# A change to a kernel

A Trainium2 kernel in raw Bass. Each change is traced through the code before it is run; then its result is given, and at the end why.

## The inputs

From the reference program:

~~~python
D_MODEL = 1024
BATCH = 1
SEQ = 1024
DEPTH = 1
ATT_HEADS = 8
ATT_KV_HEADS = 2
ATT_HEAD_DIM = 64
ATT_GROUP = ATT_HEADS // ATT_KV_HEADS
WINDOW = 128
ATT_BLOCK = 128
RET_HEADS = 4
RET_KEY_DIM = 128
RET_VAL_DIM = 256
RET_CHUNK = 128
D_FF = -(-8 * D_MODEL // (3 * 256)) * 256
EPS = 1e-6
ATT_Q_W = ATT_HEADS * ATT_HEAD_DIM
ATT_KV_W = ATT_KV_HEADS * ATT_HEAD_DIM
RET_QK_W = RET_HEADS * RET_KEY_DIM
RET_V_W = RET_HEADS * RET_VAL_DIM
IN_WIDTHS = (ATT_Q_W, ATT_KV_W, ATT_KV_W, RET_QK_W, RET_QK_W, RET_V_W, RET_V_W, D_MODEL, D_MODEL)
D_IN = sum(IN_WIDTHS)
HEAD_DIM = 64
D_MIX = D_MODEL
D_ATTN = D_MIX // 2
D_SGU = D_MIX - D_ATTN
N_ATTN_HEADS = D_ATTN // HEAD_DIM
N_SGU_GROUPS = D_SGU // HEAD_DIM
SGU_GROUP_DIM = D_SGU // N_SGU_GROUPS
D_IN_PROJ = 3 * D_ATTN + 2 * D_SGU
DILATED_BRANCHES = ((128, 1), (512, 4), (2048, 16))
SGU_CHUNK = 128
D_FF_2 = 4 * D_MODEL
N_REL_BUCKETS = 32
REL_MAX_DISTANCE = 1024
RMS_EPS = 1e-6
LN_EPS = 1e-5
NEG_INF = -1e30
def setup_inputs(seed=0):
    out = dict(first_inputs(seed))
    for name, value in second_inputs(seed + 1).items():
        if name != "x":
            out[name + "_2"] = value
    return out
def setup_inputs(seed=0):
    import zlib
    import numpy as np
    out = dict(_drawn_inputs(seed))
    spreads = {}
    factors = {'norm_mix': 2.763,
     'att_sinks': 28.688,
     'ret_gn_gain': 6.773,
     'norm_ffn': 3.451,
     'sgu_ln_b_2': 5.431}
    for name, (base, spread) in spreads.items():
        noise = np.random.default_rng([zlib.crc32(name.encode()), seed]).standard_normal(out[name].shape)
        drawn = base * np.exp(spread * noise) if base else spread * noise
        out[name] = __import__('jax').numpy.asarray(drawn.astype(out[name].dtype))
    for name, factor in factors.items():
        out[name] = (out[name] * factor).astype(out[name].dtype)
    return out
~~~

## The kernel

This version passes the check below. Parts that the changes do not touch are left out, as marked.

~~~python
import math
import numpy as np
import concourse.bass as bass
import concourse.mybir as mybir
F32 = mybir.dt.float32
F32R = mybir.dt.float32r
ALU = mybir.AluOpType
ACT = mybir.ActivationFunctionType
AX = mybir.AxisListType
P = 128
S = 1024
D = 1024
NT = 8
# ... lines 14 to 42 left out
    def inc(self, name, key, by=1):
        self.now[name] = self.now.get(name, 0) + by
        assert not self.final or self.value[name, key] == self.now[name], (name, key)
        self.value[name, key] = self.now[name]
        return self.sem(name), by
    def at(self, name, key):
        assert not self.final or (name, key) in self.value, (name, key)
        return self.sem(name), self.value.get((name, key), 1)
# ... lines 51 to 61 left out
    def take(self, key, hold=False):
# ... lines 63 to 74 left out
    def at(self, key):
        return self.place.get(key, (0, 0))[0]
# ... lines 77 to 90 left out
    def then_inc(self, sem, by=1):
        return self
    def wait_ge(self, sem, value):
        return self
# ... lines 95 to 102 left out
    def wait_ge(self, sem, value):
        if value > self.seen.get(sem.name, 0):
            self.e.wait_ge(sem, value)
            self.seen[sem.name] = value
def build(nc, a, out):
# ... lines 108 to 116 left out
    def at(name, shape, kb, dt=F32):
        return nc.alloc_sbuf_tensor_at(name, shape, dt, offset=BASE + int(kb * KB))
# ... lines 119 to 124 left out
    X = at("X", [P, NT, D], B1)
# ... lines 126 to 158 left out
    XG = at("XG", [P, 2, D], 68)
    NG = at("NG", [P, 2, D], MI + 9.5)
# ... lines 161 to 168 left out
    SM = at("SM", [P, 256], MI + 0.5)
# ... lines 170 to 199 left out
    SS = [SM[:, 24 + i * 8:32 + i * 8] for i in range(3)]
    VV = [SM[:, 48 + i * 8:56 + i * 8] for i in range(3)]
# ... lines 202 to 221 left out
    PAIR = {}
# ... lines 223 to 229 left out
    def pair(lay, m, name, i0, i1):
        n = len(order)
        PAIR[lay, m] = len(ops)
# ... lines 233 to 310 left out
    def on_pool(i):
        kind, n, pos = ops[i]
        if kind == "u":
            return n % 2 == 0 or order[n][0] == "u_out2"
        return kind in ("B11", "B21")
    def lo_done(i):
        return c.at("w_lo_p" if on_pool(i) else "w_lo_v", i)
# ... lines 318 to 361 left out
    for lay, nb in ((1, FF1), (2, FF2 // 2)):
        BLOCKS[lay] = [(0, 0, 256), (1, 0, 256), (0, 256, 256), (1, 256, 256)] + [(m, 0, 512) for m in range(2, nb)]
    BACKS = [(q, j) for j in range(4) for q in TURN]
# ... lines 365 to 367 left out
    EARLY_SUMS = [PAIR[lay, m] for lay in (1, 2) for m in (0, 1)]
    SUMS_AT = {1: {8: (0, (0, 1, 2, 3)), 12: (1, (0, 1)), 14: (1, (2, 3))},
# ... lines 370 to 398 left out
    def d_out(q, b):
        return X[:, b + 4 * (q[0] == "2"), hs(int(q[1]) - 1)]
    def row_done(lay, tt):
        k = len(CHUNKS[lay]) - 1
        if tt < 4:
            return [bk.out(("pd", lay, k, "P3", tt))]
        return [bk.out(("pd", lay, k, "P4", tt - 4)), c.at("d_v", (lay, k, "22", tt - 4))]
# ... lines 406 to 433 left out
    BEHIND = {**blocks_of(1), **blocks_of(2)}
    def pe_program(e):
        w = Waits(e)
        bk.begin()
        def open_bank(key, hold=False):
# ... lines 439 to 442 left out
        def proj_t(key, n, half, h, l, nk=8, off=0):
# ... lines 444 to 453 left out
        def proj_n(key, us, tt, first, stride4=False, late=None):
# ... lines 455 to 563 left out
        for nh in range(2):
# ... lines 565 to 619 left out
        def turns(k, backs, n):
            for _ in range(n):
                turn(k, *backs.pop(0))
        backs = list(BACKS)
        for i, (nh, tt) in enumerate(OUTS):
            w.wait_ge(*c.at("mg_l", (7, tt // 4)))
            proj_n(("out", nh, tt), out_weights("u_out", i), tt, i % 4 == 0)
            turns(2, backs, AFTER_OUT.get(i, 0))
        def strassen(lay, k, backs):
            for m, c0, wd in BLOCKS[lay]:
                for x, (p, q) in enumerate(PROD):
                    key, i = (p, lay, m, c0), PAIR[lay, m] + x
                    b = open_bank(key)
                    w.wait_ge(*lo_done(i))
                    for j in range(c0 // P, (c0 + wd) // P):
                        w.wait_ge(*bk.out(("nb", k, q, j)))
                    wh, wl = half_slot(WH, i), half_slot(WL, i)
                    for kk in range(4):
                        e.matmul(PS[:, b, 0:wd], wl[:, blk(kk)], op_moving(q, kk, c0, wd, 0),
                                 start=(kk == 0), stop=False)
                        e.matmul(PS[:, b, 0:wd], wh[:, blk(kk)], op_moving(q, kk, c0, wd, 1), start=False, stop=False)
                        mm = e.matmul(PS[:, b, 0:wd], wh[:, blk(kk)], op_moving(q, kk, c0, wd, 0),
                                      start=False, stop=(kk == 3))
                    mm.then_inc(*bk.fill(key))
                    used(i, key)
                    if c0 == 0 and m in AFTER_PROD:
                        turns(k, backs, AFTER_PROD[m][x])
        def ffn_down(lay):
            last = len(STEPS[lay])
            for n, (k, p) in enumerate(STEPS[lay]):
                g = len(CHUNKS[lay][k])
                def part(i, b):
# ... lines 652 to 663 left out
                    elif b == 3 and n < last - 1:
# ... lines 665 to 678 left out
        strassen(1, 2, backs)
# ... lines 680 to 683 left out
        for tt in range(NT):
# ... lines 685 to 709 left out
        for tt in range(NT):
# ... lines 711 to 773 left out
        backs = list(BACKS)
        for i, (nh, tt) in enumerate(OUTS):
            w.wait_ge(*bk.out(("ot", n2 - 1)))
            proj_n(("o2", nh, tt), out_weights("u_out2", i), tt, i % 4 == 0,
                   late=f"sg_l{tt // 4}" if i < 2 else None)
            turns(4, backs, AFTER_OUT.get(i, 0))
        strassen(2, 4, backs)
        ffn_down(2)
    def act_program(e):
        w = Waits(e)
        n_split = [0]
        def split():
            i = n_split[0]
            n_split[0] += 1
            kind, n, pos = ops[i]
            for p in places(i):
                if p >= NHS:
                    w.wait_ge(*bk.full(LAST.get(p - NHS)))
            if kind[0] == "T":
                w.wait_ge(*c.at("w_t", i))
            elif kind == "u":
                w.wait_ge(*c.at(f"raw{n % NRAW}", n))
            else:
                r = n + (kind == "B22")
                w.wait_ge(*c.at(f"raw{r % NRAW}", r))
            dst, src = (whole_slot(WH, n), WRAW[:, n % NRAW, :]) if kind == "u" else (half_slot(WH, i), b_tile(kind, n))
            e.activation(dst, src, ACT.Copy).then_inc(*c.inc("w_hi", i))
        def feed(key):
            while n_split[0] < len(ops) and ready(n_split[0], key):
                split()
        def square(k, tt, acc, junk=None):
            if junk is None:
                e.activation(xn(tt), wide(X[:, tt, :]), ACT.Square,
                             accum_out=acc).then_inc(*c.inc("n_sq", (k, tt)))
            else:
                e.activation(junk, X[:, tt, :], ACT.Square, accum_out=acc).then_inc(*c.inc("n_sq", (k, tt)))
# ... lines 810 to 818 left out
        for tt in range(4):
            if tt >= 2:
                back(1, tt - 2)
                split()
            w.wait_ge(*c.at(f"x{tt}", 1))
            square(1, tt, SS[0][:, tt:tt + 1])
        for i, (j, lo, wd) in enumerate(OPEN):
            if i < 4:
                split()
# ... lines 828 to 836 left out
            if i < 4:
                w.wait_ge(*c.at(f"x{4 + i}", 1))
                square(1, 4 + i, SS[0][:, 4 + i:5 + i])
# ... lines 840 to 895 left out
        for nh in range(2):
# ... lines 897 to 961 left out
            e.activation(op_cols(q, j, 0), PS[:, bk.at(key), :].rearrange("p (k t) -> p k t", k=4),
                         ACT.Copy).then_inc(*c.inc("h_hi", key))
        def turns(k, backs, n):
            for _ in range(n):
                turn(k, *backs.pop(0))
        backs = list(BACKS)
        for i, (nh, tt) in enumerate(OUTS):
            if i in COMPLETE:
                w.wait_ge(*bk.out(("out", 0, tt)))
# ... lines 971 to 977 stand in the diff
            for i in items:
                o, op = DLIST[lay].index((n, i)), DOP[lay, n, i]
                if o < 8:
                    m, c0, wd = BLOCKS[lay][-1]
                    w.wait_ge(*bk.full((("P6", "P7")[o // 4], lay, m, c0)))
                else:
                    w.wait_ge(*d_read(lay, *DLIST[lay][o - 8]))
                w.wait_ge(*d_source(lay, k, a_kind, i))
                e.activation(d_slot(lay, n, i, 0), d_tile(a_kind, i), ACT.Copy).then_inc(*c.inc("d_ah", (lay, n, i)))
                w.wait_ge(*half_read(ops[op][2] - NHS))
# ... lines 988 to 994 stand in the diff
                q11 = quarter(lay, m, "11")[:, cs]
                for x, (p, q) in enumerate(PROD):
                    key = p, lay, m, c0
                    if p == "P1":
                        if gate and m >= 2:
                            for c1, _ in parts(lay, m - 1):
                                w.wait_ge(*c.at("f_m", (m - 1, c1, "11")))
                        elif not gate:
                            w.wait_ge(*c.at("xs4", 1 if lay == 1 else 3))
                            before = m - 2 if up else m - 1
                            for c1, w1 in parts(lay, before) if before >= 0 else []:
                                if c1 < c0 + wd and c0 < c1 + w1:
                                    w.wait_ge(*c.at(f"h11_{c1 // 256}", (lay, before, c1)))
                        w.wait_ge(*bk.full(key))
                        e.activation(q11, PS[:, bk.at(key), 0:wd], ACT.Copy).then_inc(*bk.free(key))
                    elif gate and p in DONE:
                        t = quarter(lay, m, DONE[p])[:, cs]
                        w.wait_ge(*bk.out(key))
                        e.activation(t, t, fn).then_inc(*c.inc("g_s", key))
                    elif lay == 2 and p == "P2":
                        w.wait_ge(*bk.out(key))
                        e.activation(q11, q11, fn).then_inc(*c.inc("f_r", (m, c0)))
                        w.wait_ge(*c.at("f_r", (m, c0)))
# ... lines 1018 to 1026 stand in the diff
                    if (m, c0, wd) == BLOCKS[lay][-1] and p == "P4":
                        d_split(lay, 0, range(4, len(CHUNKS[lay][0])))
        def ffn_down(lay, fin):
            last = len(STEPS[lay])
            for n, (k, p) in enumerate(STEPS[lay]):
                if n and STEPS[lay][n - 1][1] == "P1":
                    for b in range(4):
                        key = d_key(lay, n - 1, b)
                        if k:
                            w.wait_ge(*c.at("d_v", (lay, k - 1, "22", b)))
# ... lines 1037 to 1048 left out
                elif n == last - 2:
# ... lines 1050 to 1059 left out
        def square_g(tt):
            w.wait_ge(*c.at("n_f", (3, tt)))
            e.activation(xn(tt), wide(X[:, tt, :]), ACT.Square,
                         accum_out=SS[0][:, tt:tt + 1]).then_inc(*c.inc("n_sq", (31, tt)))
        def scale_x2(tt):
            w.wait_ge(*c.at("n_x", (3, tt)))
            w.wait_ge(*c.at("n_r", (3, tt)))
            e.activation(X[:, tt, :], X[:, tt, :], ACT.Copy,
                         scale=RQ[:, 8 + tt:9 + tt]).then_inc(*c.inc("x2_ok", tt))
        def fin1(g, s):
            tt = 4 * g + s
            if s in range(4):
                for done in row_done(1, tt):
                    w.wait_ge(*done)
                square(3, tt, SS[1][:, tt:tt + 1])
            if s - 1 in range(4):
                square_g(tt - 1)
        strassen(1, 2, ACT.Silu, backs)
# ... lines 1078 to 1089 left out
        for tt in range(NT):
# ... lines 1091 to 1112 left out
        for tt in range(1, NT, 2):
# ... lines 1114 to 1137 left out
        for s in range(n2 + 6):
# ... lines 1139 to 1175 left out
            if NT < s < n2 and s % 8 == 7 and ready(n_split[0], ("s2", s)):
                split()
# ... lines 1178 to 1184 left out
        def front3(tt):
            w.wait_ge(*c.at("n_res", tt))
            square(4, tt, SS[0][:, tt:tt + 1])
        backs = list(BACKS)
        for i, (nh, tt) in enumerate(OUTS):
            key = "o2", nh, tt
            w.wait_ge(*bk.full(key))
            if i in COMPLETE:
                e.activation(xn(tt)[:, 0:4, :], PS[:, bk.at(key), :].rearrange("p (k c) -> p k c", k=4), ACT.Square,
                             accum_out=SS[1][:, tt:tt + 1]).then_inc(*c.inc("n_sq", (5, tt)))
                front3(tt)
            else:
                e.activation(X[:, tt, hs(nh)], PS[:, bk.at(key), :], ACT.Square,
                             accum_out=SS[2][:, tt:tt + 1]).then_inc(*c.inc("n_sq", (50, tt)))
            turns(4, backs, AFTER_OUT.get(i, 0))
            if i < 15:
                feed(key)
        def fin2(g, s):
            tt = 4 * g + s
            if s >= 4:
                return
            for done in row_done(2, tt):
                w.wait_ge(*done)
# ... lines 1208 to 1217 stand in the diff
    def dve_program(e):
        w = Waits(e)
        n_split = [0]
        def split(i):
            kind, n, pos = ops[i]
            w.wait_ge(*c.at("w_hi", i))
            if kind == "u":
                hi, lo, raw = whole_slot(WH, n), whole_slot(WL, n), WRAW[:, n % NRAW, :]
            else:
                hi, lo, raw = half_slot(WH, i), half_slot(WL, i), b_tile(kind, n)
            e.tensor_tensor(lo, raw, hi.bitcast(F32), ALU.subtract).then_inc(*c.inc("w_lo_v", i))
        def feed(key):
            while n_split[0] < len(ops) and ready(n_split[0], key):
                if not on_pool(n_split[0]):
                    split(n_split[0])
                n_split[0] += 1
# ... lines 1234 to 1241 left out
        def variance(k, tt, ss, vv):
            w.wait_ge(*c.at("n_sq", (k, tt)))
            e.tensor_scalar(vv[:, tt:tt + 1], ss[:, tt:tt + 1], 1.0 / D, EPS, ALU.mult,
                            ALU.add).then_inc(*c.inc("n_v", (k, tt)))
        def norm(k, tt, gain):
            variance(k, tt, SS[0], VV[0])
            w.wait_ge(*c.at("n_r", (k, tt)))
            e.scalar_tensor_tensor(out=xn(tt), in0=wide(X[:, tt, :]), scalar=RR[0][:, tt:tt + 1], in1=wide(gain),
                                   op0=ALU.mult, op1=ALU.mult).then_inc(*c.inc("n_x", (k, tt)))
        for tt in range(4):
            if tt >= 2:
                back(1, tt - 2)
                if not on_pool(tt - 2):
                    split(tt - 2)
            w.wait_ge(*c.at("gb0", 1))
            norm(1, tt, GB[:, :])
        for i, (j, lo, wd) in enumerate(OPEN):
            if i < 4 and not on_pool(2 + i):
                split(2 + i)
            n_split[0] = max(n_split[0], min(3 + i, 6))
            key = "aq", j, lo // 512
            if lo == 256:
                w.wait_ge(*bk.full(key))
                e.tensor_scalar(AQ[:, j, hs(0)], PS[:, bk.at(key), :], 0.125, None,
                                ALU.mult).then_inc(*bk.free(key))
# ... lines 1267 to 1284 left out
        for s in range(n1 + 4):
            if s < n1:
# ... lines 1287 to 1299 left out
                e.tensor_scalar(AN[:, m:m + 2], AM[:, m:m + 2], -1.0, None, ALU.mult).then_inc(*c.inc("a_n", s))
# ... lines 1301 to 1329 left out
        for i in range(16):
# ... lines 1331 to 1336 left out
            e.tensor_tensor(TB[:, i % 2, :], PS[:, bk.at(key), :], TA[:, i % 2, :],
                            ALU.mult).then_inc(*bk.free(key))
# ... lines 1339 to 1345 left out
        for nh in range(2):
# ... lines 1347 to 1355 left out
        for s in range(nr + 3):
            if s < nr:
# ... lines 1358 to 1362 left out
                e.tensor_tensor(STM[:, s % 2, :], PS[:, bk.at(key), 0:128], DECT[:, h, :],
                                ALU.mult).then_inc(*bk.free(key))
# ... lines 1365 to 1367 left out
            if 0 <= q < nr:
# ... lines 1369 to 1372 left out
                e.tensor_scalar(ON[:, o, :], PS[:, bk.at(("ro", q)), 0:256], RS[:, sb + 6:sb + 7],
                                RS[:, sb + 9:sb + 10], ALU.subtract, ALU.mult).then_inc(*bk.free(("ro", q)))
            q = s - 1
            if 0 <= q < nr:
# ... lines 1377 to 1382 left out
                if t < NT - 1:
# ... lines 1384 to 1387 left out
                    else:
                        e.scalar_tensor_tensor(
                            out=STATE[:, h, :], in0=STATE[:, h, :], scalar=float(GAM[h] ** 128),
                            in1=PS[:, bk.at(key), 0:256], op0=ALU.mult, op1=ALU.add).then_inc(*bk.free(key))
        w.wait_ge(*c.at("small", "all"))
        w.wait_ge(*bk.out(("rot", nr - 1)))
        for i in range(16):
            j, half = i // 2, i % 2
            w.wait_ge(*bk.out(("rg", j, half)))
            e.scalar_tensor_tensor(out=QK[:, j, hs(half)], in0=QK[:, j, hs(half)], scalar=GAIN[:, j:j + 1],
                                   in1=TB[:, i % 2, :], op0=ALU.mult, op1=ALU.mult).then_inc(*c.inc("rg_m", i))
# ... lines 1399 to 1401 left out
        for i, (n, half) in enumerate(RO2):
# ... lines 1403 to 1408 left out
            e.tensor_tensor(MR[:, i % 2, :], PS[:, bk.at(key), :], MG[:, i % 2, 0, :],
                            ALU.mult).then_inc(*bk.free(key))
# ... lines 1411 to 1419 left out
        def turns(k, backs, n):
            for _ in range(n):
                turn(k, *backs.pop(0))
        backs = list(BACKS)
        for i, (nh, tt) in enumerate(OUTS):
            key = "out", nh, tt
            w.wait_ge(*bk.full(key))
            w.wait_ge(*c.at(f"x{tt}", 2))
            e.tensor_tensor(X[:, tt, hs(nh)], PS[:, bk.at(key), :], X[:, tt, hs(nh)],
                            ALU.add).then_inc(*bk.free(key))
            if i in COMPLETE:
# ... lines 1431 to 1437 stand in the diff
            for i in items:
                op = DOP[lay, n, i]
                w.wait_ge(*c.at("d_ah", (lay, n, i)))
                e.tensor_tensor(d_slot(lay, n, i, 1), d_tile(a_kind, i), d_slot(lay, n, i, 0).bitcast(F32),
                                ALU.subtract).then_inc(*c.inc("d_al", (lay, n, i)))
                w.wait_ge(*c.at("w_hi", op))
                e.tensor_tensor(half_slot(WL, op), d_weights(lay, n, i), half_slot(WH, op).bitcast(F32),
                                ALU.subtract).then_inc(*c.inc("w_lo_v", op))
                n_split[0] = op + 1
# ... lines 1447 to 1457 left out
        def strassen(lay, k, backs, also=None):
            for m, c0, wd in BLOCKS[lay]:
# ... lines 1460 to 1472 left out
                for x, (p, q) in enumerate(PROD):
# ... lines 1474 to 1480 left out
                    elif p == "P7":
# ... lines 1482 to 1485 left out
                    elif p == "P5":
# ... lines 1487 to 1491 left out
                    elif p == "P2":
# ... lines 1493 to 1495 left out
                    elif p == "P4":
                        w.wait_ge(*bk.full(key))
                        e.tensor_tensor(q21, ps, q21, ALU.add).then_inc(*bk.free(key))
                    elif p == "P3":
                        w.wait_ge(*bk.full(key))
                        w.wait_ge(*c.at("b_y", ("P5", lay, m, c0)))
                        e.tensor_tensor(q12, ps, q12, ALU.add).then_inc(*bk.free(key))
                    if lay == 2 and p in ("P5", "P4", "P3"):
                        t = quarter(2, m, DONE[p])[:, cs]
                        w.wait_ge(*bk.out(key))
                        e.scalar_tensor_tensor(out=t, in0=t, scalar=0.0, in1=t, op0=ALU.max,
                                               op1=ALU.mult).then_inc(*c.inc("f_m2", (m, c0, DONE[p])))
                    if c0 == 0 and m in AFTER_PROD:
# ... lines 1509 to 1515 stand in the diff
                    if (m, c0, wd) == BLOCKS[lay][-1] and p == "P4":
                        d_split(lay, 0, range(4, len(CHUNKS[lay][0])))
        def ffn_down(lay, fin):
            last = len(STEPS[lay])
            def add(n, b):
                k, p = STEPS[lay][n]
                key, ps = d_key(lay, n, b), PS[:, bk.at(d_key(lay, n, b)), :]
                w.wait_ge(*bk.full(key))
                if p == "P2":
                    w.wait_ge(*place_written(k, b))
                    e.tensor_tensor(d_out("11", b), ps, d_out("11", b), ALU.add).then_inc(*bk.free(key))
                elif p == "P5" and k == 0 and lay == 2:
# ... lines 1528 to 1531 left out
                elif p == "P5":
# ... lines 1533 to 1540 left out
                elif p == "P6":
# ... lines 1542 to 1544 left out
                elif p == "P7":
# ... lines 1546 to 1548 left out
                elif p in ("P3", "P4"):
# ... lines 1550 to 1582 left out
        def first_sum(tt):
            v, ve = RQ[:, tt:tt + 1], RQ[:, 16 + tt:17 + tt]
            w.wait_ge(*c.at("n_sq", (3, tt)))
            e.tensor_scalar(v, SS[1][:, tt:tt + 1], 1.0 / D, EPS, ALU.mult, ALU.add).then_inc(*c.inc("n_v", (3, tt)))
            e.tensor_scalar(ve, SS[1][:, tt:tt + 1], EPS / D, EPS * EPS, ALU.mult, ALU.add).then_inc(
                *c.inc("n_t", (tt, 0)))
        def second_sum(tt):
            w.wait_ge(*c.at("n_sq", (31, tt)))
            w.wait_ge(*c.at("n_t", (tt, 0)))
            e.scalar_tensor_tensor(out=RQ[:, 24 + tt:25 + tt], in0=SS[0][:, tt:tt + 1], scalar=1.0 / D,
                                   in1=RQ[:, 16 + tt:17 + tt], op0=ALU.mult, op1=ALU.add).then_inc(
                                       *c.inc("n_v", (31, tt)))
        def both_norms(tt):
            w.wait_ge(*c.at("n_r", (31, tt)))
            w.wait_ge(*c.at("gb1", 1))
            e.scalar_tensor_tensor(out=xn(tt), in0=wide(X[:, tt, :]), scalar=RQ[:, 32 + tt:33 + tt],
                                   in1=wide(NG[:, 1, :]), op0=ALU.mult, op1=ALU.mult).then_inc(*c.inc("n_x", (3, tt)))
# ... lines 1600 to 1607 left out
        strassen(1, 2, backs)
# ... lines 1609 to 1615 left out
        for tt in range(NT):
# ... lines 1617 to 1625 left out
            e.tensor_scalar(V2[:, tt, :], V2[:, tt, :], ls[:, 6:7], ls[:, 9:10], ALU.subtract,
                            ALU.mult).then_inc(*c.inc("z_n", tt))
# ... lines 1628 to 1636 left out
        for j in range(8):
# ... lines 1638 to 1640 left out
            e.tensor_scalar(bass.AP(row.tensor, row.offset + (127 if j < 4 else 0),
                                    [row.ap[0], [256, 4], [-1 if j < 4 else 1, 128]]),
                            PS[:, bk.at(key), :].rearrange("p (l r) -> p r l", r=4), 0.125 if j < 4 else 1.0, None,
                            ALU.mult).then_inc(*bk.free(key))
# ... lines 1645 to 1658 left out
        for tt in range(0, NT, 2):
# ... lines 1660 to 1668 left out
        for s in range(n2 + 7):
            if s < n2:
# ... lines 1671 to 1673 left out
                if i == 0:
                    for name in ("ga", "gb0", "gb1", "gc0", "gc1"):
# ... lines 1676 to 1690 left out
                e.tensor_scalar(AN[:, p:p + 1], AM[:, p:p + 1], -1.0, None, ALU.mult).then_inc(*c.inc("c_n", s))
# ... lines 1692 to 1714 left out
        n_split[0] = max(n_split[0], OPU[U["u_out2", 7]] + 1)
# ... lines 1716 to 1725 left out
        backs = list(BACKS)
        def half_sum(nh, tt):
            w.wait_ge(*c.at("n_sq", (50, tt)))
            e.tensor_scalar(VV[2][:, tt:tt + 1], SS[2][:, tt:tt + 1], 1.0 / D, EPS, ALU.mult,
                            ALU.add).then_inc(*c.inc("n_v", (50, tt)))
            by_weight(nh, tt)
        def by_weight(nh, tt):
            key = "o2", nh, tt
            e.tensor_tensor(X[:, tt, hs(nh)], PS[:, bk.at(key), :], GP[:, 0, hs(nh)], ALU.mult).then_inc(*bk.free(key))
        def whole_row(i, nh, tt):
            w.wait_ge(*c.at("n_sq", (5, tt)))
            w.wait_ge(*c.at("n_v", (50, tt)))
            e.scalar_tensor_tensor(out=VV[1][:, tt:tt + 1], in0=SS[1][:, tt:tt + 1], scalar=1.0 / D,
                                   in1=VV[2][:, tt:tt + 1], op0=ALU.mult, op1=ALU.add).then_inc(*c.inc("n_v", (5, tt)))
            by_weight(nh, tt)
            r = COMPLETE.index(i)
            w.wait_ge(*bk.out(("o2", 0, tt)))
            w.wait_ge(*bk.out(("o2", 1, tt)))
            w.wait_ge(*c.at("n_r", (5, tt)))
            w.wait_ge(*c.at(f"xr{r % 2}", (2, tt)))
            e.scalar_tensor_tensor(out=X[:, tt, :], in0=X[:, tt, :], scalar=RR[1][:, tt:tt + 1],
                                   in1=XR[:, r % 2, :], op0=ALU.mult, op1=ALU.add).then_inc(*c.inc("n_res", tt))
        def second_norm(tt):
            w.wait_ge(*c.at("gb1", 2))
            w.wait_ge(*c.at("n_r", (4, tt)))
            e.scalar_tensor_tensor(out=xn(tt), in0=wide(X[:, tt, :]), scalar=RR[0][:, tt:tt + 1], in1=wide(GP[:, 1, :]),
                                   op0=ALU.mult, op1=ALU.mult).then_inc(*c.inc("n_x", (4, tt)))
        w.wait_ge(*c.at("gb0", 4))
        normed = []
        for i, (nh, tt) in enumerate(OUTS):
# ... lines 1756 to 1760 left out
                second_norm(OUTS[i - 1][1])
                normed.append(OUTS[i - 1][1])
            if i in COMPLETE:
                variance(4, tt, SS[0], VV[0])
            if i - 1 in COMPLETE and len(normed) % 2 == 0:
                row_sums(len(normed) // 2 - 1)
            turns(4, backs, AFTER_OUT.get(i, 0))
            if i < 15:
                feed(("o2", nh, tt))
# ... lines 1770 to 1790 stand in the diff
            fin2(1, s)
    def pool_program(e):
        w = Waits(e)
        n_split = [0]
        def split(i):
            kind, n, pos = ops[i]
            w.wait_ge(*c.at("w_hi", i))
            if kind == "u":
                hi, lo, raw = whole_slot(WH, n), whole_slot(WL, n), WRAW[:, n % NRAW, :]
            else:
                hi, lo, raw = half_slot(WH, i), half_slot(WL, i), b_tile(kind, n)
            e.tensor_tensor(lo, raw, hi.bitcast(F32), ALU.subtract).then_inc(*c.inc("w_lo_p", i))
        def sums_of_tiles(i, which=range(4)):
            n = ops[i][1]
            for r in (n, n + 1):
                w.wait_ge(*c.at(f"raw{r % NRAW}", r))
            t = {kind: b_tile(kind, n) for kind in BTILES + ["B12"]}
            four = ((2, "T3", "B22", "B12", ALU.subtract), (1, "T2", "T3", "B11", ALU.add),
                    (3, "T1", "B12", "B11", ALU.subtract), (5, "T4", "B21", "T2", ALU.subtract))
            for x, kind, left, right, sign in [four[y] for y in which]:
                if i >= 7 and ops[i - 7][0] == "B11":
                    w.wait_ge(*lo_done(i - 7 + x))
                if kind == "T2":
                    w.wait_ge(*c.at("w_t", i + 2))
                if kind == "T4":
                    w.wait_ge(*c.at("w_t", i + 1))
                e.tensor_tensor(t[kind], t[left], t[right], sign).then_inc(*c.inc("w_t", i + x))
        def feed(key):
            while n_split[0] < len(ops) and (ops[n_split[0]][0] == "d" or ready(n_split[0], key)):
                i = n_split[0]
                if ops[i][0] == "B11" and i not in EARLY_SUMS:
                    sums_of_tiles(i)
                if on_pool(i):
                    split(i)
                n_split[0] += 1
# ... lines 1826 to 1842 left out
        for tt in range(4):
            if tt >= 2 and on_pool(tt - 2):
                split(tt - 2)
            rsqrt(1, tt, VV[0][:, tt:tt + 1], RR[0][:, tt:tt + 1])
        for i, (j, lo, wd) in enumerate(OPEN):
            if i < 4 and on_pool(2 + i):
                split(2 + i)
            n_split[0] = max(n_split[0], min(3 + i, 6))
            if lo == 512:
                feed(("aq", j, 1))
            if i < 4:
                rsqrt(1, 4 + i, VV[0][:, 4 + i:5 + i], RR[0][:, 4 + i:5 + i])
# ... lines 1855 to 1861 left out
        for s in range(n1 + 4):
# ... lines 1863 to 1865 left out
            if 0 <= q < n1:
                lo, p, m = 128 if A1[q][0] == 0 else 0, q % 4, 2 * (q % 4)
                w.wait_ge(*c.at("a_r", q))
                e.tensor_scalar(PB[:, p, 1, lo:256], PB[:, p, 1, lo:256], AR[:, m + 1:m + 2], None,
                                ALU.mult).then_inc(*c.inc("a_sc1", q))
# ... lines 1871 to 1878 left out
        for nh in range(2):
# ... lines 1880 to 1885 left out
        for s in range(nr + 3):
            if s < nr:
                t, h = R1[s]
                if t > 0:
# ... lines 1890 to 1892 left out
                    e.tensor_tensor(RQD[:, s % 2, :], QK[:, 2 * h, blk(t)], DECQ[:, h, :],
                                    ALU.mult).then_inc(*c.inc("r_q", s))
# ... lines 1895 to 1897 left out
            if 0 <= q < nr:
                sb = 12 * (q % 3)
                w.wait_ge(*c.at("r_b", (q, 1)))
                e.tensor_scalar(RS[:, sb + 8:sb + 9], RS[:, sb + 7:sb + 8], 1.0, EPS, ALU.mult,
# ... lines 1902 to 1921 left out
            w.wait_ge(*c.at("n_x", (k, j + 4)))
            e.tensor_tensor(s3, a11, s1, ALU.subtract).then_inc(*c.inc("s_op", (k, j, "S3")))
            e.tensor_tensor(s1, s1, a22, ALU.add).then_inc(*c.inc("s_op", (k, j, "S1")))
            w.wait_ge(*c.at("s_op", (k, j, "S1")))
            e.tensor_tensor(s2, s1, a11, ALU.subtract).then_inc(*c.inc("s_op", (k, j, "S2")))
            w.wait_ge(*c.at("s_op", (k, j, "S2")))
            e.tensor_tensor(s4, a12, s2, ALU.subtract).then_inc(*c.inc("s_op", (k, j, "S4")))
        for i, (nh, tt) in enumerate(OUTS):
            if i in COMPLETE:
# ... lines 1931 to 1937 stand in the diff
            for m, c0, wd in BLOCKS[lay]:
                for x, (p, q) in enumerate(PROD):
                    key = p, lay, m, c0
                    if lay == 1 and m % 2 == 1 and p in DONE:
                        qq = DONE[p]
                        t, g = quarter(1, m, qq)[:, c0:c0 + wd], quarter(1, m - 1, qq)[:, c0:c0 + wd]
# ... lines 1944 to 1950 stand in the diff
            m, c0, wd = BLOCKS[lay][-1]
            for k, chunk in enumerate(CHUNKS[lay]):
                def add_v(q, p, b):
                    w.wait_ge(*bk.out(("pd", lay, k, p, b)))
                    if q in ("12", "22"):
                        w.wait_ge(*bk.out(("pd", lay, k, "P5", b)))
                    elif k:
                        w.wait_ge(*bk.out(("pd", lay, k - 1, "P2" if q == "11" else "P4", b)))
                    elif lay == 1:
# ... lines 1960 to 1983 left out
        def fin1(g, s):
# ... lines 1985 to 1987 left out
            if s in range(4):
                tt = 4 * g + s
                w.wait_ge(*c.at("gb0", 3))
                w.wait_ge(*c.at("n_sq", (3, tt)))
                e.tensor_tensor(X[:, tt, :], X[:, tt, :], NG[:, 0, :], ALU.mult).then_inc(*c.inc("n_f", (3, tt)))
# ... lines 1993 to 1995 left out
        strassen(1)
# ... lines 1997 to 2003 left out
        for tt in range(NT):
# ... lines 2005 to 2007 left out
            e.tensor_scalar(ls[:, 8:9], ls[:, 7:8], 1.0, LN_EPS, ALU.mult, ALU.add).then_inc(*c.inc("z_e", tt))
# ... lines 2009 to 2011 left out
            e.tensor_tensor(V2[:, tt, :], V2[:, tt, :], LNG[:, :], ALU.mult).then_inc(*c.inc("z_g", tt))
# ... lines 2013 to 2020 left out
        for i in range(8):
# ... lines 2022 to 2024 left out
            e.tensor_tensor(U2[:, j, hs(ch)], U2[:, j, hs(ch)], SGT[:, i % 2, :],
                            ALU.mult).then_inc(*c.inc("s_u", i))
# ... lines 2027 to 2043 left out
        for s in range(n2):
# ... lines 2045 to 2049 left out
            if NT < s < n2 and s % 8 == 7 and ready(n_split[0], ("s2", s)):
                if on_pool(n_split[0]):
                    split(n_split[0])
                    w.wait_ge(*lo_done(n_split[0]))
                n_split[0] += 1
# ... lines 2055 to 2063 left out
                            ALU.subtract).then_inc(*c.inc("s_op", (4, j, "S3")))
        def row_sum4(j):
            w.wait_ge(*c.at("s_ov", (j, "S2")))
            e.tensor_tensor(op_rows("S4", j), op_rows("A12", j), op_rows("S2", j),
                            ALU.subtract).then_inc(*c.inc("s_op", (4, j, "S4")))
        rows = 0
        for i, (nh, tt) in enumerate(OUTS):
            if i in COMPLETE:
                rsqrt(5, tt, VV[1][:, tt:tt + 1], RR[1][:, tt:tt + 1])
            if i - 1 in COMPLETE:
# ... lines 2074 to 2079 stand in the diff
                row_sum4(rows // 2 - 1)
            if i < 15:
# ... lines 2082 to 2102 stand in the diff
        for s in range(4):
            fin2(1, s)
    def sync_program(e):
        w = Waits(e)
        n_fetch = [0]
        def fetch():
            n = n_fetch[0]
            n_fetch[0] += 1
            if n >= NRAW:
                splits, tsum = RAW_USERS[n - NRAW]
# ... lines 2113 to 2136 left out
        def feed(key):
            while n_fetch[0] < len(order) and order[n_fetch[0]][0] != "d" and fetchable(n_fetch[0], key):
                fetch()
        def down_tiles(key):
            if key in T_LOAD:
# ... lines 2142 to 2144 left out
                elif 3 <= g < 24:
                    w.wait_ge(*c.at(f"ts{t_set(g)}", ("out", g - 2)))
                elif g == 2:
# ... lines 2148 to 2157 left out
        e.dma_start(X[:, 0, :], a["x"][0]).then_inc(*c.inc("x0", 1, 16))
        e.dma_start(GB[:, :], bcast(a["norm_mix"], D)).then_inc(*c.inc("gb0", 1, 16))
        for t in range(1, NT):
            e.dma_start(X[:, t, :], a["x"][t]).then_inc(*c.inc(f"x{t}", 1, 16))
# ... lines 2162 to 2191 left out
        for nh in range(2):
# ... lines 2193 to 2221 left out
                w.wait_ge(*c.at("mg_a", i))
                load_mg(i + 2)
            feed(("ro2", *RO2[i]))
        w.wait_ge(*bk.full(("ro2", 7, 1)))
        for t in PO:
            e.dma_start(X[:, t, :], a["x"][t]).then_inc(*c.inc(f"x{t}", 2, 16))
        e.dma_start(GF[:, :], bcast(a["norm_ffn"], D)).then_inc(*c.inc("gb0", 2, 16))
        for i, (nh, tt) in enumerate(OUTS):
            if i in COMPLETE:
# ... lines 2231 to 2237 stand in the diff
            chunk, row, col = CHUNKS[lay][k][4 * half:4 * half + 4], int(kind[1]) - 1, int(kind[2]) - 1
            t0, g = chunk[0], len(chunk)
            for t in chunk:
                mt = 2 * t + 1 if lay == 1 else t
                for c1, _ in parts(lay, mt):
                    for qq in QUARTERS:
                        w.wait_ge(*c.at(f"h{qq}_{c1 // 256}", (lay, mt, c1)))
            s = scr_h[lay][2 * t0 + col]
            src = bass.AP(s.tensor, s.offset + 512 * row, [[S, P], [2 * P * S, g], [1, 512]])
# ... lines 2247 to 2249 left out
        def strassen(lay):
            for m, c0, wd in BLOCKS[lay]:
                for x, (p, q) in enumerate(PROD):
                    key = p, lay, m, c0
                    if (m, c0, wd) == BLOCKS[lay][-1]:
                        for kind, half in FIRST_IN.get(p, ()):
                            w.wait_ge(*bk.full(key))
                            load_quarter(lay, 0, kind, half)
                        while p == "P7" and n_fetch[0] <= DUNIT[lay, 0, 2]:
                            fetch()
                        while p == "P2" and n_fetch[0] <= DUNIT[lay, 0, 4]:
                            fetch()
                        while p == "P4" and n_fetch[0] < DUNIT[lay, 1, 0]:
                            fetch()
                    if (lay == 2 or m % 2 == 1) and p in DONE:
                        qq = DONE[p]
                        if lay == 1:
                            w.wait_ge(*c.at("f_m", (m, c0, qq)))
                        else:
                            w.wait_ge(*(c.at("f_s", (m, c0)) if p == "P2" else c.at("f_m2", (m, c0, qq))))
# ... lines 2270 to 2276 stand in the diff
            m, c0, wd = BLOCKS[lay][-1]
            def load_x1(n):
                w.wait_ge(*bk.full(("P3", lay, m, c0)))
                for q in QUARTERS if n else ():
                    w.wait_ge(*c.at(f"h{q}_0", (lay, m, c0)))
                for tt in range(4 * n, 4 * n + 4):
                    w.wait_ge(*c.at(f"xs{tt}", 1))
                e.dma_start(X[:, 4 * n:4 * n + 4, :], scr_x1[4 * n:4 * n + 4].rearrange("t p d -> p t d")).then_inc(
                    *c.inc(f"xr{n}", "x1", 16))
# ... lines 2286 to 2315 left out
        def store_x2(tt):
            w.wait_ge(*c.at("x2_ok", tt))
            e.dma_start(scr_x2[tt], X[:, tt, :]).then_inc(*c.inc(f"xs{tt}", 2, 16))
        def fin1(tt):
            if tt == -2:
                e.dma_start(NG[:, 0, :], bcast(a["final_norm"], D)).then_inc(*c.inc("gb0", 3, 16))
                e.dma_start(NG[:, 1, :], bcast(a["g_pre_mix_2"], D)).then_inc(*c.inc("gb1", 1, 16))
# ... lines 2323 to 2326 left out
        strassen(1)
# ... lines 2328 to 2336 left out
        for tt in range(4):
# ... lines 2338 to 2346 left out
        for tt in range(4, NT):
# ... lines 2348 to 2395 left out
                    w.wait_ge(*bk.out(("s2", s)))
                    load_g(h + 2)
                if s > NT:
                    n_lo += 1
                    fetch_split()
        w.wait_ge(*bk.full(("ot", n2 - 1)))
        w.wait_ge(*c.at("sg_l0", 3))
        w.wait_ge(*c.at("sg_l1", 3))
        e.dma_start(GP[:, 0, :], bcast(a["g_post_mix_2"], D)).then_inc(*c.inc("gb0", 4, 16))
        e.dma_start(GP[:, 1, :], bcast(a["g_pre_ffn_2"], D)).then_inc(*c.inc("gb1", 2, 16))
# ... lines 2406 to 2412 stand in the diff
                if r + 2 < NT:
                    load_xr(XR, 2, scr_x2, PO[r + 2], r % 2)
                e.dma_start(scr_x3[tt], X[:, tt, :]).then_inc(*c.inc(f"xs{tt}", 3, 16))
        def store_out(tt):
            w.wait_ge(*c.at("n_out", tt))
            e.dma_start(out[tt], X[:, tt, :]).then_inc(*c.inc(f"xs{tt}", 4, 16))
        def fin2(tt):
            if tt == -2:
                e.dma_start(NG[:, 0, :], bcast(a["g_post_ffn_2"], D)).then_inc(*c.inc("gb0", 5, 16))
# ... lines 2422 to 2433 left out
        strassen(2)
# ... lines 2435 to 2552 left out
~~~

## The check

Each version is built for the chip and then run in the instruction-level simulator with its race detector on. The run must end, and the outputs must be finite and agree with the reference within bounds. A version can fail by a data race, a semaphore race, a deadlock, NaN or inf, wrong values, a read of memory that it has not written, or a refusal by the build. The simulator fills memory that was never written with NaN and refuses most reads of bytes that still belong to an earlier tile. The race detector takes semaphore waits and drains, with what follows from them, as order. Queue order serves between TensorE's matmuls and transposes, except in the row-tile case below; on another engine it does not order a compute instruction's write after an earlier compute instruction's read, whatever the distance. It also counts as data races, when nothing orders them, two engines on one PSUM bank and 32-partition quadrant, reads included; two matmuls from different row tiles of one tiling mode into one bank and quadrant; and two Pool instructions in which different Q7 cores both read or both write the same 16 partitions, the cores being counted from each operand's start partition. A wait on an engine's compute instruction covers its earlier compute instructions. Most reads of SBUF or PSUM bytes last written under another tensor's name are refused, padding included.

## Change 1, to the kernel above

~~~diff
--- before.py
+++ after.py
@@ -971,7 +971,8 @@
                 w.wait_ge(*bk.out(("out", 1, tt)))
                 square(2, tt, SS[0][:, tt:tt + 1])
             turns(2, backs, AFTER_OUT.get(i, 0))
-            feed(("out", nh, tt))
+            if i < 15:
+                feed(("out", nh, tt))
         def d_split(lay, n, items):
             k, p = STEPS[lay][n]
             a_kind = DPROD[p][0]
@@ -988,7 +989,7 @@
                 w.wait_ge(*c.at(f"raw{ops[op][1] % NRAW}", ops[op][1]))
                 e.activation(half_slot(WH, op), d_weights(lay, n, i), ACT.Copy).then_inc(*c.inc("w_hi", op))
                 n_split[0] = op + 1
-        def strassen(lay, k, fn, backs, also=None):
+        def strassen(lay, k, fn, backs):
             for m, c0, wd in BLOCKS[lay]:
                 cs = slice(c0, c0 + wd)
                 gate, up = lay == 1 and m % 2 == 0, lay == 1 and m % 2 == 1
@@ -1018,9 +1019,9 @@
                         e.activation(q11, q11, ACT.Square).then_inc(*c.inc("f_s", (m, c0)))
                     if c0 == 0 and m in AFTER_PROD:
                         turns(k, backs, AFTER_PROD[m][x])
-                        if also and m == 0:
-                            also(x)
-                    if BEHIND[key][0]:
+                        if m == 0:
+                            split()
+                    if BEHIND[key][0] and (m, c0) != (0, 0):
                         feed(BEHIND[key][0])
                     if (m, c0, wd) == BLOCKS[lay][-1] and p == "P5":
                         d_split(lay, 0, range(4))
@@ -1208,10 +1209,7 @@
             if tt >= 1:
                 w.wait_ge(*c.at("n_sq", (6, tt - 1)))
             square(6, tt, SS[1][:, tt:tt + 1], SQ[:, :])
-        def last_weights(x):
-            if x < 2:
-                split()
-        strassen(2, 4, ACT.Relu, backs, last_weights)
+        strassen(2, 4, ACT.Relu, backs)
         ffn_down(2, fin2)
         for s in range(4):
             fin2(1, s)
@@ -1431,7 +1429,8 @@
                 w.wait_ge(*c.at("gb0", 2))
                 norm(2, tt, GF[:, :])
             turns(2, backs, AFTER_OUT.get(i, 0))
-            feed(key)
+            if i < 15:
+                feed(key)
         def d_split(lay, n, items):
             k, p = STEPS[lay][n]
             a_kind = DPROD[p][0]
@@ -1509,7 +1508,11 @@
                         turns(k, backs, AFTER_PROD[m][x])
                         if also and m == 0:
                             also(x)
-                    if BEHIND[key][0]:
+                        if m == 0:
+                            if not on_pool(n_split[0]):
+                                split(n_split[0])
+                            n_split[0] += 1
+                    if BEHIND[key][0] and (m, c0) != (0, 0):
                         feed(BEHIND[key][0])
                     if (m, c0, wd) == BLOCKS[lay][-1] and p == "P5":
                         d_split(lay, 0, range(4))
@@ -1770,21 +1773,24 @@
         def last_row(x):
             if x == 0:
                 second_norm(PO[7])
-            elif x == 1:
-                split(n_split[0])
-                n_split[0] += 2
         def finish(tt):
             w.wait_ge(*c.at("n_r", (6, tt)))
-            w.wait_ge(*c.at("n_f", (6, tt)))
+            w.wait_ge(*(c.at("n_f", (6, tt)) if tt < 4 else c.at("n_g", tt)))
             w.wait_ge(*c.at(f"xr{tt // 6}", (3, 0)))
             e.scalar_tensor_tensor(out=X[:, tt, :], in0=XG[:, tt % 2, :], scalar=RR[1][:, tt:tt + 1],
                                    in1=NX[tt // 6][:, tt % 6, :], op0=ALU.mult, op1=ALU.add).then_inc(*c.inc("n_out", tt))
         def fin2(g, s):
             tt = 4 * g + s
+            if s - 1 in range(4):
+                variance(6, tt - 1, SS[1], VV[1])
             if s - 2 in range(4):
                 finish(tt - 2)
-            if s - 1 in range(4):
-                variance(6, tt - 1, SS[1], VV[1])
+            if g == 1 and s < 4:
+                for done in row_done(2, tt):
+                    w.wait_ge(*done)
+                w.wait_ge(*c.at("gb0", 5))
+                w.wait_ge(*c.at("n_out", tt - 2))
+                e.tensor_tensor(XG[:, tt % 2, :], X[:, tt, :], NG[:, 0, :], ALU.mult).then_inc(*c.inc("n_g", tt))
         strassen(2, 4, backs, last_row)
         ffn_down(2, fin2)
         for s in range(4, N_ROWS):
@@ -1931,7 +1937,8 @@
                 rsqrt(2, tt, VV[0][:, tt:tt + 1], RR[0][:, tt:tt + 1])
                 if tt >= 4:
                     row_sums(2, tt - 4)
-            feed(("out", nh, tt))
+            if i < 15:
+                feed(("out", nh, tt))
             if i in SUMS_AT[1]:
                 sums_of_tiles(PAIR[1, SUMS_AT[1][i][0]], SUMS_AT[1][i][1])
         def strassen(lay):
@@ -1944,7 +1951,11 @@
                         w.wait_ge(*c.at("g_s", (p, 1, m - 1, c0)))
                         w.wait_ge(*bk.out(key))
                         e.tensor_tensor(t, t, g, ALU.mult).then_inc(*c.inc("f_m", (m, c0, qq)))
-                    if BEHIND[key][0]:
+                    if (m, c0) == (0, 0):
+                        if on_pool(n_split[0]):
+                            split(n_split[0])
+                        n_split[0] += 1
+                    elif BEHIND[key][0]:
                         feed(BEHIND[key][0])
         def ffn_down(lay, fin):
             last = len(STEPS[lay])
@@ -2074,6 +2085,8 @@
                 rows += 1
                 if rows % 2 == 0:
                     row_sum3(rows // 2 - 1)
+            if i == 15:
+                sums_of_tiles(PAIR[2, SUMS_AT[2][16][0]], SUMS_AT[2][16][1])
             if i in COMPLETE:
                 rsqrt(4, tt, VV[0][:, tt:tt + 1], RR[0][:, tt:tt + 1])
             if i - 1 in COMPLETE and rows % 2 == 0:
@@ -2082,21 +2095,18 @@
                 feed(("o2", nh, tt))
             if i in SUMS_AT[2]:
                 sums_of_tiles(PAIR[2, SUMS_AT[2][i][0]], SUMS_AT[2][i][1])
-        n_split[0] += 1
-        split(n_split[0])
-        n_split[0] += 1
         row_sums(4, 3)
-        sums_of_tiles(PAIR[2, SUMS_AT[2][16][0]], SUMS_AT[2][16][1])
         def fin2(g, s):
             tt = 4 * g + s
             if s >= 4:
                 return
-            for done in row_done(2, tt):
-                w.wait_ge(*done)
-            w.wait_ge(*c.at("gb0", 5))
-            if tt >= 2:
-                w.wait_ge(*c.at("n_out", tt - 2))
-            e.tensor_tensor(XG[:, tt % 2, :], X[:, tt, :], NG[:, 0, :], ALU.mult).then_inc(*c.inc("n_f", (6, tt)))
+            if g == 0:
+                for done in row_done(2, tt):
+                    w.wait_ge(*done)
+                w.wait_ge(*c.at("gb0", 5))
+                if tt >= 2:
+                    w.wait_ge(*c.at("n_out", tt - 2))
+                e.tensor_tensor(XG[:, tt % 2, :], X[:, tt, :], NG[:, 0, :], ALU.mult).then_inc(*c.inc("n_f", (6, tt)))
             rsqrt(6, tt, VV[1][:, tt:tt + 1], RR[1][:, tt:tt + 1])
         strassen(2)
         ffn_down(2, fin2)
@@ -2231,7 +2241,8 @@
                 w.wait_ge(*bk.out(("out", 0, tt)))
                 w.wait_ge(*bk.out(("out", 1, tt)))
                 e.dma_start(scr_x1[tt], X[:, tt, :]).then_inc(*c.inc(f"xs{tt}", 1, 16))
-            feed(("out", nh, tt))
+            if i < 15:
+                feed(("out", nh, tt))
         def load_xr(buf, k, scr, t, slot):
             e.dma_start(buf[:, slot, :], scr[t]).then_inc(*c.inc(f"xr{slot}", (k, t), 16))
         def load_quarter(lay, k, kind, half):
@@ -2270,7 +2281,7 @@
                         f, t0 = 2 * (m // 2 if lay == 1 else m) + (qq[1] == "2"), 512 * (qq[0] == "2") + c0
                         e.dma_start(scr_h[lay][f][:, t0:t0 + wd], quarter(lay, m, qq)[:, c0:c0 + wd]).then_inc(
                             *c.inc(f"h{qq}_{c0 // 256}", (lay, m, c0), 16))
-                    if BEHIND[key][1]:
+                    if BEHIND[key][1] and (m, c0) != (0, 0):
                         feed(BEHIND[key][1])
         def ffn_down(lay, fin):
             last = len(STEPS[lay])
@@ -2406,7 +2417,8 @@
         load_xr(XR, 2, scr_x2, PO[0], 0)
         load_xr(XR, 2, scr_x2, PO[1], 1)
         for i, (nh, tt) in enumerate(OUTS):
-            feed(("o2", nh, tt))
+            if i < 15:
+                feed(("o2", nh, tt))
             if i in COMPLETE:
                 r = COMPLETE.index(i)
                 w.wait_ge(*c.at("n_res", tt))
~~~

### Trace

1. The hunks, in order.
   - ACT "out" loop: the feed at i = 15 is dropped.
   - ACT `strassen`: `also` goes. One `split()` follows each product of block (0, 0), seven in all, and the keyed feed is skipped there.
   - ACT tail: `last_weights` (two forced splits) goes.
   - DVE "out" loop: the feed at i = 15 is dropped.
   - DVE `strassen`: seven `n_split` steps in block (0, 0), splitting where `not on_pool`, with the feed skipped.
   - DVE `last_row` loses its one split and its step of two. `finish` waits on the new semaphore `n_g` for tt >= 4. `fin2` runs `variance` before `finish` and writes XG rows 4 to 7.
   - Pool "out" loop: no feed at 15. Pool `strassen` takes seven steps in (0, 0).
   - Pool "o2" loop: the entry-16 tile sums move into i = 15, and the forced split after the loop goes. Pool `fin2` writes XG only for g = 0.
   - Sync: both OUTS loops skip the feed at 15, and (0, 0) skips its feed.

2. Do the three counters stay together? ACT, DVE and Pool each feed the same keys for i < 15, then each takes seven unconditional steps. ACT and DVE step under `c0 == 0 and m in AFTER_PROD` with m == 0. The old `also(x)` calls under m == 0 were needed for layer 2, so 0 is a key of AFTER_PROD. Pool steps under `(m, c0) == (0, 0)`. Both mean seven products of one block. After that all three resume `feed` at the same blocks.

3. Which op comes first in the seven? `sums_of_tiles` puts B11 at pair offset 0, T2 at 1, T3 at 2, T1 at 3 and T4 at 5. That leaves B21 and B22 for offsets 4 and 6, and the product order P1, P6, P7, P5, P2, P4, P3 makes them B21 at 4 and B22 at 6. Only B11 and B21 are on Pool. In the old layer 2 the first forced op was DVE's and the second Pool's. So the start is offset 3 (T1, B21), or offset 6 followed by the next pair's B11.

4. Could the start be offset 3 of pair 1? Then the seven would reach pair 2, whose B11 is not in EARLY_SUMS. The Pool forced branch calls no `sums_of_tiles`, so that would lose the `w_t` increments. The old code argues against it. If entry 16 carries T1 of pair 1, as layer 1's last entry `(1, (2, 3))` does, ACT's forced T1 would have waited for `w_t` from sums that Pool issued only after `split` of B21. That split waits for `w_hi` from ACT's following split. The old kernel would have hung, yet it passes. SUMS_AT[2] itself is left out, so this rests on the likeness of the two layers.

5. Could the start be offset 3 of pair 0? In layer 1, Pool's sums at i = 14 cover indices 2 and 3 of pair 1. They wait `lo_done(i - 7 + x)` for offsets 3 and 5 of pair 0. Old DVE at i = 15 ran `norm(2, ...)`, which waits on a Pool `rsqrt` issued after those sums, and only then reached feed(15). If 15 is in COMPLETE, offsets 3 to 5 of pair 0 were therefore already split by i = 14. Layer 2 has the same weight layout. The start is then offset 6 of pair 0, and the seven are B22 of pair 0 and offsets 0 to 5 of pair 1. That set lies inside EARLY_SUMS.

6. Does each forced op arrive before its use? ACT splits pair 0's B22 at x = 0, and PE needs it for P3 at x = 6. Pair 1's six are needed in block (1, 0). Its B22, offset 6, is left to `feed(BEHIND[key][0])` in block (1, 0), ahead of P3 there. `BEHIND` is filled in left-out lines. ACT's `split` still waits `bk.full(LAST...)` for each place, and the DVE and Pool splits wait `w_hi`, which follows that wait, so the reuse of WH and WL stays ordered.

7. Do the sums moved to i = 15 hang? Pool now runs them before `rsqrt(4, PO[7])`, and DVE's `second_norm(PO[7])` at x = 0 needs that. The sums wait on `lo_done` of pair 0 offsets 3 and 5, which DVE made in feeds up to 14, and on raw units. An earlier sums entry for pair 1 would wait for both raw units already. `rsqrt(5, tt)` precedes the sums, so DVE's `whole_row` can finish and Sync's `n_res` wait with it. No cycle forms with the start of step 5.

8. Pool's old split of pair 1's B11 preceded `row_sums(4, 3)`; it now follows it. `row_sums` needs `n_x(4, PO[7])` from DVE at x = 0, which comes before DVE's first forced split. That direction is acyclic.

9. Sync without feed 15 and without feeds in (0, 0): raw units for pairs 0 and 1 serve sums at i = 8 to 15 and so are fetched earlier. Pair 2 is first multiplied in the fifth block, and Sync feeds resume at (1, 0).

10. XG in DVE `fin2(1, s)`. At s = 0, row 4 goes to slot 0 and waits `n_out` of row 2, whose `finish(2)` belongs to `fin2(0, 4)`. At s = 1, row 5 waits on row 3, from `fin2(0, 5)`. At s = 2, `finish(4)` runs in the same call before row 6 is written. At s = 3, `finish(5)` comes before row 7. DVE would hang on itself if `fin2(1, 0)` came before `fin2(0, 4)` in its program. The calls inside `ffn_down` are left out, but `for s in range(4, N_ROWS)` afterwards shows that s = 0 to 3 are called within it, and the natural order puts group 0 first.

11. Are the XG accesses ordered? Pool's write of row 2 precedes `finish(2)` through `n_f`, and `n_out` of that finish precedes DVE's write of row 4. The Trainium skill's VectorE page says the DRAIN does not make a same-engine read-after-write safe without a semaphore; `finish` closes that with `c.at("n_g", tt)`. The product's read of X comes before `finish` overwrites X by the same wait, and ACT's `square(6, tt)` read comes before it through `n_sq`, `n_v` and `n_r`. `row_done` and `gb0` 5 guard X and NG as they did on Pool.

12. Does `variance` before `finish` stall? At s = 2, `variance(6, tt - 1)` waits on ACT's square of a row whose `row_done` is earlier. ACT waits on no `finish` for that. For g = 1, s = 2: `variance(6, 5)`, then `finish(4)` waits `n_r(6, 4)`, fed by `variance(6, 4)` at s = 1. At s = 5 only `finish` runs. Pool's `rsqrt(6, tt)` for g = 1 no longer waits on `n_out`, which removes an edge.

13. Operands: the new `tensor_tensor` on DVE reads X and NG and writes XG, all fp32 SBUF on 128 partitions. `n_g` has one incrementer, in row order. No remaining printed line waits on `n_f` (6, tt >= 4).

14. Weighing: no fault follows from the printed lines. The riskiest places are the start of the seven forced splits, a hang or a build refusal if wrong, and the `n_out` wait in `fin2(1, 0)`. The new XG write itself is closed by `w.wait_ge(*c.at("n_out", tt - 2))` and its read by `n_g`. The forecast is a pass, with deadlock as the main alternative.

Verdict before the run: it passes the check (chance of passing: 80 in 100).

### Result

The version passed the check. It also gave the right result on a Trainium2 chip.

## Why change 1 passed

A near version deadlocked:

~~~text
DeadlockException: Deadlock detected!
simulate(): machine quiescent with 9 timeline(s) still parked — deadlock:
  Core 0: ACT waits for SP, SP waits for DVE, DVE waits for ACT.
  Core 0: ACT is stuck at I-4569 (EventSemaphore, just before kernel.py:1010): h11_0 (Sem179) is 176 and must be >= 192. SP I-1194 (DMACopy, kernel.py:2281) would add 16, but comes 3 instructions after I-1188, where SP is stuck; 15 more instructions would add to it.
  Core 0: SP is stuck at I-1188 (DMACopy, kernel.py:2129): w_lo_v (Sem119) is 245 and must be >= 246. DVE I-9483 (TensorTensor, kernel.py:1226) would add 1, but comes 1 instruction after I-9481, where DVE is stuck; 182 more instructions would add to it.
[cut]
~~~

From that version to this one:

~~~diff
--- before.py
+++ after.py
@@ -2242,5 +2242,6 @@
                 w.wait_ge(*bk.out(("out", 1, tt)))
                 e.dma_start(scr_x1[tt], X[:, tt, :]).then_inc(*c.inc(f"xs{tt}", 1, 16))
-            feed(("out", nh, tt))
+            if i < 15:
+                feed(("out", nh, tt))
         def load_xr(buf, k, scr, t, slot):
             e.dma_start(buf[:, slot, :], scr[t]).then_inc(*c.inc(f"xr{slot}", (k, t), 16))
@@ -2417,5 +2418,6 @@
         load_xr(XR, 2, scr_x2, PO[1], 1)
         for i, (nh, tt) in enumerate(OUTS):
-            feed(("o2", nh, tt))
+            if i < 15:
+                feed(("o2", nh, tt))
             if i in COMPLETE:
                 r = COMPLETE.index(i)
~~~

The riskiest place is when Sync refills raw tiles while the other engines defer their splits. ACT, DVE and Pool now all skip the feed at i = 15 and take seven forced steps in block (0, 0), in which ACT splits every op and DVE and Pool share the second halves by `on_pool`; later splits wait for the keyed feed. In layer 2 Sync therefore must not fetch at i = 15 either. The line is `if i < 15:` above Sync's `feed`, in both output loops.

The near version lacks only that line. There SP stops at a fetch DMA: `w_lo_v` is 245 and needs 246. The DVE split that adds 1 comes one instruction after I-9481, where DVE waits for ACT; what it waits on is not shown in the message as printed. ACT stands at the `h11_0` wait (176, needs 192) that belongs to P1 in `strassen`. SP's I-1194 would add 16, but stands 3 instructions behind its own fetch. That closes the ring ACT, SP, DVE.

Likely this is layer 2: 176 is 11 stores of 16, which fits layer 1's odd m, and the twelfth is block (0, 0)'s. ACT would then be at P1 of block (1, 0), before the feed that makes the eighth split. With the gate, SP stores that quarter in `strassen` before its next feed. The rule, from code and message: a queue must not block on a refill ahead of the store that the splitting engine awaits before its split.

The trace in hindsight. The forecast rested mostly on steps 2 to 7, on the counters and the seven forced splits. Step 9 touched the deciding lines but asked only whether Sync's skipped feeds arrive too late; the near run shows that an ungated feed fetches too early and blocks SP before its store, so the real risk went unnamed. Steps 3 to 7 guessed at left-out PROD and SUMS_AT[2], and step 6 left BEHIND unseen. Step 10 rested on unseen `fin2` calls in `ffn_down`; the pass settles that this `n_out` wait does not hang, and that the sums moved to i = 15 do not either. The message fits step 5's start, whose eighth op is pair 1's B22 on DVE, without proving it.

To carry over. When splits are moved later on the consuming engines, check that the DMA queue's refill feed moves with them: a refill that waits for a deferred split must not stand ahead of a store that the splitting engine waits for before that split.
